# A change to a kernel

A Trainium2 kernel in raw Bass. Each change is traced through the code before it is run; then its result is given, and at the end why.

## The inputs

From the reference program:

~~~python
D_MODEL = 1024
BATCH = 1
SEQ = 256
DEPTH = 1
MIX_W = D_MODEL
HEAD_DIM = 64
ATTN_W = MIX_W // 2
N_ATTN_HEADS = ATTN_W // HEAD_DIM
N_KV_HEADS = 2
KV_W = N_KV_HEADS * HEAD_DIM
WINDOW = 128
BLOCK = 128
RET_W = MIX_W - ATTN_W
N_RET_HEADS = 4
RET_HEAD_DIM = RET_W // N_RET_HEADS
RET_CHUNK = 128
IN_W = ATTN_W + 2 * KV_W + 4 * RET_W
D_FF = 2816
CONV_WIDTH = 3
RMS_EPS = 1e-6
GN_EPS = 1e-6
MASK_VALUE = -1e30
CHUNK = 64
N_HEADS_A = 4
HEAD_DIM_A = 64
WIDTH_A = N_HEADS_A * 2 * HEAD_DIM_A
Q_BLOCK = 128
N_HEADS_B = 8
HEAD_DIM_B = 64
WIDTH_B = N_HEADS_B * HEAD_DIM_B
N_PREV_CHUNKS = 8
REL_CLIP = 128
IN_COLS = 3 * WIDTH_A + 3 * WIDTH_B + 2 * D_MODEL
N_EXPERTS = 32
TOP_K = 4
D_FF_2 = 1024
SWIGLU_ALPHA = 1.702
SWIGLU_LIMIT = 7.0
EXPERT_BLOCK = 128
DEEPNORM_ALPHA = (2 * DEPTH) ** 0.25
DEEPNORM_BETA = (8 * DEPTH) ** -0.25
LN_EPS = 1e-5
_drawn_inputs = setup_inputs
def setup_inputs(seed=0):
    out = dict(first_inputs(seed))
    for name, value in second_inputs(seed + 1).items():
        if name != "x":
            out[name + "_2"] = value
    return out
def setup_inputs(seed=0):
    import zlib
    import numpy as np
    out = dict(_drawn_inputs(seed))
    spreads = {}
    factors = {'mix_post_norm': 2.766,
     'ffn_pre_norm': 2.836,
     'conv_b': 5.997,
     'ffn_post_norm': 4.146,
     'b_gate_2': 8.0,
     'lambda_q1_2': 8.0,
     'lambda_k1_2': 8.0,
     'lambda_q2_2': 64.0,
     'lambda_k2_2': 52.688,
     'subln_w_2': 7.486,
     'rel_bias_2': 8.0,
     'w_branch_b_2': 2.949,
     'ln1_b_2': 2.677,
     'b_router_2': 19.418,
     'b_exp_in_2': 26.366,
     'b_exp_out_2': 8.0,
     'ln2_b_2': 2.85}
    for name, (base, spread) in spreads.items():
        noise = np.random.default_rng([zlib.crc32(name.encode()), seed]).standard_normal(out[name].shape)
        drawn = base * np.exp(spread * noise) if base else spread * noise
        out[name] = __import__('jax').numpy.asarray(drawn.astype(out[name].dtype))
    for name, factor in factors.items():
        out[name] = (out[name] * factor).astype(out[name].dtype)
    return out
~~~

## The kernel

This version passes the check below. Parts that the changes do not touch are left out, as marked.

~~~python
from contextlib import ExitStack
import numpy as np
import concourse.bass as bass
from concourse import mybir
F32 = mybir.dt.float32
BF16 = mybir.dt.bfloat16
I32 = mybir.dt.int32
U32 = mybir.dt.uint32
F32R = mybir.dt.float32r
ALU = mybir.AluOpType
ACT = mybir.ActivationFunctionType
AX = mybir.AxisListType
P = 128
D = 1024
SEQ = 256
T = SEQ // P
KD = D // P
HEAD = 64
RET_HEADS, RET_DIM = 4, 128
F_UP = 2816
NF = F_UP // P
E = 32
FE = 1024
XS = 32
# ... lines 25 to 27 left out
SLOTS = TRIO * XS
PASSES = -(-SEQ // SLOTS)
TURNS = E + -(-SEQ * 4 // SLOTS) + 1
EARLY = 5
GROUPS = (((0, XS),), ((0, 2 * XS),), ((0, 2 * XS), (2 * XS, XS)))
HALF = 512
KEYS = P + 2 * P
NEG = -1e30
RMS_EPS, GN_EPS, LN_EPS = 1e-6, 1e-6, 1e-5
ALPHA = 2.0 ** 0.25
LAM_INIT = 0.8 - 0.6
ALIBI_HEADS, BAND_HEADS = 4, 8
# ... lines 40 to 48 left out
def tables():
# ... lines 50 to 82 left out
    alibi = np.zeros((P, ALIBI_HEADS, KEYS), np.float32)
    for h in range(ALIBI_HEADS):
        slope = 2.0 ** (-8.0 * (h + 1) / ALIBI_HEADS)
        for t, (a, n) in enumerate(((0, P), (P, SEQ))):
            q, k = np.arange(P)[:, None] + P * t, np.arange(n)[None, :]
            alibi[:, h, a:a + n] = np.where(k // 64 <= q // 64, -slope * np.abs(q - k), NEG)
    return {"tab_stay": stay, "tab_mix1": t1, "tab_alibi": alibi}
EVENTS = """
x_in tab_stay_in tab1_in cols_in small_in router_in tab2_in rows_in rows_out toep_in toep_ps toep_ready ln12_in bias_in
# ... lines 92 to 98 stand in the diff
mixed_ps post_ready
hi0 hi1 hi2 hi3 lo0 lo1 lo2 lo3 step0 step1 step2 step3 hT_lo y0_hi y1_hi y0_lo y1_lo m2_hi m2_lo m2_step oD_ready
# ... lines 101 to 107 left out
def program(nc, ins, out):
    x_dram = ins["x"].rearrange("b (t p) d -> p (b t) d", p=P)
    out_dram = out.rearrange("b (t p) d -> p (b t) d", p=P)
    with ExitStack() as ctx:
# ... lines 112 to 118 left out
        def splits(*places):
            with ExitStack() as early:
                return [early.enter_context(nc.sbuf_tensor(name, [P, *shape], dt)) for name, dt, *shape in places]
# ... lines 122 to 126 left out
        big_mem = ctx.enter_context(nc.sbuf_tensor("big_mem", [P, KD * 2 * FE + KD * D], F32))
        late = ctx.enter_context(nc.sbuf_tensor("late", [P, T * D], F32))
        x = ctx.enter_context(nc.sbuf_tensor("x", [P, T, D], F32))
        def sb(name, *shape, dt=F32):
            return ctx.enter_context(nc.sbuf_tensor(name, [P, *shape], dt))
# ... lines 132 to 158 left out
        m2 = carve(big_mem, attn + [
            ("qaT", (4, SEQ)), ("kaT", (4, SEQ)), ("va", (T, HALF)), ("qbT", (4, SEQ)), ("kbT", (4, SEQ)), ("vb", (T, HALF)),
            ("gateT", (16, SEQ)), ("oD", (T, HALF)), ("oaT", (4, SEQ)), ("obT", (4, SEQ)),
            ("junk", (T, P)), ("alibi", (ALIBI_HEADS, KEYS)), ("toep", (BAND_HEADS, SEQ))])
# ... lines 163 to 174 left out
        hT = sb("hT", KD, SEQ)
        mergedT = late[:].rearrange("p (k n) -> p k n", k=KD)
        h1 = h
        last_h = late[:].rearrange("p (t d) -> p t d", t=T)
        bias_parts = moe["bias"].bitcast(BF16).rearrange("p (n z) -> p n z", z=2)[:, 0:2 * FE, 1]
        own = moe["own"].bitcast(BF16)
        aT_all = x[:].rearrange("p t d -> p (t d)")
        back_all = hT[:].rearrange("p k n -> p (k n)").rearrange("p (b n) -> p b n", n=SEQ)
        bc = sb("bc", 4, D)
# ... lines 184 to 187 left out
        lamv = sb("lamv", 4, HEAD)
        subw = sb("subw", P)
# ... lines 190 to 196 stand in the diff
        lg = sb("lg", T, E)
        lg_const = sb("lg_const", 2, E)
# ... lines 199 to 210 left out
        further = sb("further", 2, E + 1, dt=I32)
        key = sb("key", E)
# ... lines 213 to 218 stand in the diff
        tri = stay[:, TRI:TRI + P]
        ones = stay[:, ONES:ONES + P]
        ps = ctx.enter_context(nc.psum_tensor("ps", [P, 8, 512], F32))
        block = ctx.enter_context(nc.Block())
        def both(banks):
            return ps[:, banks:banks + 2, :].rearrange("p a b -> p (a b)")
# ... lines 225 to 233 stand in the diff
            bank, at = (4 + k // 4, k % 4) if t == 0 else ((6, 7, 0, 1)[k // 2], k % 2)
# ... lines 235 to 255 left out
        def _(sp):
            def load(n, src):
                if n >= 3:
                    sp.wait_ge(s[used[n - 3][0]], used[n - 3][1])
# ... lines 260 to 266 stand in the diff
            sp.dma_start(stage[88:96, 1, :], ins["ln1_g_2"][0].rearrange("(f p) -> f p", p=P)).then_inc(s["cols_in"], 16)
            sp.dma_start(stage[96:104, 1, :], ins["ln1_b_2"][0].rearrange("(f p) -> f p", p=P)).then_inc(s["cols_in"], 16)
# ... lines 269 to 298 left out
            for c in range(6):
                if 9 + c == UP + 3:
                    sp.wait_ge(s["lo2"], NF // 2)
                load(9 + c, w_rows("w_down", 4 * c, min(4, NF - 4 * c)))
# ... lines 303 to 309 stand in the diff
            load(26, w_rows("w_branch_b_2", 0, 4))
# ... lines 311 to 337 left out
            with sp.Fori(2, E) as e:
# ... lines 339 to 349 stand in the diff
                pool.wait_ge(s["hi3"], j + 1)
                nc.gpsimd.tensor_tensor(quarter(w_lo, 3), up_slot[1][:, :, 1, :], quarter(w_hi, 3).bitcast(F32), ALU.subtract).then_inc(s["lo3"], 1)
            pool.wait_ge(s["m2_lo"], 2)
            for p in range(2, 40):
                pool.wait_ge(s["m2_hi"], p + 1)
                nc.gpsimd.tensor_tensor(split_piece(w2_lo, p), piece(p), split_piece(w2_hi, p).bitcast(F32), ALU.subtract).then_inc(s["m2_lo"], 1)
            pool.wait_ge(s["branch_ps"], KD)
            nc.gpsimd.memset(moe["bias"], 0.0).then_inc(s["bias_zeroed"], 1)
            nc.gpsimd.memset(moe["gateT"], 0.0).then_inc(s["gateT_zeroed"], 1)
        @block.tensor
# ... lines 360 to 377 stand in the diff
                        last.then_inc(s["tile_ps"], 1)
# ... lines 379 to 508 left out
            def mixed(n, t, lo, hi):
                for k in range(lo, hi):
                    last = mm(ps[:, 2 * t + n, :], m1["catT"][:, k, P * t:P * (t + 1)], cols8[(6 + n) % 3][:, k, :],
                              start=(k == 0), stop=(k == KD - 1))
                return last
# ... lines 514 to 522 left out
            last.then_inc(s["proj_ps"], 1)
            landed(pe, 7)
            for t in range(T):
# ... lines 526 to 535 stand in the diff
# ... lines 536 to 538 left out
            with pe.Fori(0, NF // 2) as j:
                for u in range(2):
                    pe.wait_ge(s[f"conv{u}"], j + 1)
                    for g in range(2):
                        b = 2 * u + g
                        pe.wait_ge(s[f"lo{b}"], j + 1)
                        for k in range(KD):
                            if u == 0 and g == 0 and k % 4 == 0:
                                pe.wait_ge(s["hT_lo"], 3 * KD // 2 + k)
# ... lines 548 to 557 stand in the diff
                    mm(out_t, y_hi[:, k, tok], w_lo[:, b, col], start=False, stop=False)
                    last = mm(out_t, y_lo[:, k, tok], w_hi[:, b, col], start=False, stop=(k == NF - 1))
                return last
            for u in range(2):
                pe.wait_ge(s[f"y{u}_lo"], NF // 2)
            for k in range(NF - 4):
                pe.wait_ge(s[f"lo{k % 4}"], NF // 2 + k // 4 + 1)
                down(k, 0)
# ... lines 566 to 583 stand in the diff
                    last.then_inc(s["toep_ps"], 1)
            pe.wait_ge(s["const_ready"], 1)
# ... lines 586 to 707 left out
            def gather(lo, hi, bank=7):
                for k in range(lo, hi):
                    c = SLOTS * (k % EARLY)
                    for t in range(T):
                        last = mm(ps[:, bank, c:c + SLOTS], h1[:, t, SEQ * (k // 2) + k % 2:SEQ * (k // 2 + 1):2], moe["picks"][:, t, :], start=(t == 0), stop=(t == T - 1))
                if hi in (EARLY, KD):
                    last.then_inc(s["gather_ps"], 1)
# ... lines 715 to 784 left out
            pe.sem_inc(s["combined"], 1)
# ... lines 786 to 791 left out
            base_reg, turn_reg = pe.alloc_register("pe_base"), pe.alloc_register("pe_turn")
            pe.reg_mov(base_reg, 0)
            pe.reg_mov(turn_reg, 0)
            def one_pass(blocks, landed_all, load_next):
# ... lines 796 to 812 left out
# ... lines 813 to 823 stand in the diff
            pe.reg_mov(extra_reg, pe.value_load(further[0:1, 0, 0:1], min_val=0, max_val=TRIO - 1))
            pe.reg_mov(more_reg, pe.value_load(further[0:1, 1, 0:1], min_val=0, max_val=PASSES - 1))
# ... lines 826 to 856 left out
        def _(act):
            run = nc.scalar.activation
            act.dma_start(stage[BGATE:BGATE + 16, 0, :], ins["b_gate_2"][0].rearrange("(f p) -> f p", p=P)).then_inc(s["cols_in"], 16)
            act.dma_start(stage[0:44, 1, :], cw[88:132]).then_inc(s["cols_in"], 16)
# ... lines 861 to 886 stand in the diff
                    if k % each == each - 1:
                        last.then_inc(s["tile_hi"], 1)
            def tile_high2(t):
                for q in range(2):
                    act.wait_ge(s["tile_ps"], 6 + 2 * t + q + 1)
                    run(hT2_hi[:, 4 * q:4 * q + 4, P * t:P * (t + 1)], ps[:, 4 + 2 * t + q, :].rearrange("p (k n) -> p k n", k=4),
                        ACT.Copy).then_inc(s["tile_hi"], 1)
# ... lines 894 to 911 left out
            def values(u):
                b = 4 + 2 * (u % 2)
                act.wait_ge(s["pv_ps"], u + 1)
                if u < 4:
                    run(m1["catT"][:, u, :], ps[:, b, 0:SEQ], ACT.Copy).then_inc(s["pv_out"], 1)
                elif u < 8:
                    head = m2["oD"][:, :, P * (u - 4):P * (u - 3)]
# ... lines 919 to 925 stand in the diff
                if lo <= j - 2 < hi:
# ... lines 927 to 929 left out
                if lo <= j < hi and with_exps:
# ... lines 931 to 938 stand in the diff
            copied(2, two(m1["qT"], 2), ps[:, 1, :])
            act.wait_ge(s["rows_ready"], 1)
            act.dma_start(rows_dram, rows[0:BAND_HEADS, :]).then_inc(s["rows_out"], 16)
# ... lines 942 to 951 left out
            for t in range(T):
                act.wait_ge(s["proj_ps"], 10 + t)
                run(m1["gate"][:, t, :], ps[:, t, :], ACT.Silu).then_inc(s["proj_act"], 1)
            attend(4, 0, 4)
            copied(12, m1["qrT"].rearrange("p a b -> p (a b)"), both(2))
# ... lines 957 to 963 stand in the diff
                u, g = b // 2, b % 2
                act.wait_ge(s[f"up{u}_in"], 32 * j + 32)
                if not isinstance(j, int):
                    act.wait_ge(s[f"step{b}"], j)
                run(quarter(w_hi, b), up_slot[u][:, :, g, :], ACT.Copy).then_inc(s[f"hi{b}"], 1)
# ... lines 969 to 982 stand in the diff
                act.wait_ge(s[f"y{u}"], j + 1)
                for g in range(2):
                    f = 2 * j + u + NF * g
                    last = run(ff["conv"][:, u, g, :], ps[:, 4 + u, SEQ * g:SEQ * (g + 1)], ACT.Identity,
                               bias=cols[:, bass.ds(CBIAS + f, 1)], scale=cols[:, bass.ds(TAP2 + f, 1)])
# ... lines 988 to 1021 left out
            def high(p):
                if p >= 40:
                    return
                if p % 4 == 0:
                    landed(act, 15 + p // 4)
                if p > W2:
                    act.wait_ge(s["m2_step"], p - W2 + 1)
                run(split_piece(w2_hi, p), piece(p), ACT.Copy).then_inc(s["m2_hi"], 1)
            def toep_half(i):
                act.wait_ge(s["toep_ps"], i + 1)
# ... lines 1032 to 1051 stand in the diff
                p = 4 * (n - 15)
# ... lines 1053 to 1088 left out
            for g in range(4):
# ... lines 1090 to 1096 stand in the diff
            for i in range(2):
                for g in range(2):
                    c = KD * g + 4 * i
                    v = m2["gateT"][:, c:c + 4, :].rearrange("p a b -> p (a b)")
                    run(v, v, ACT.Sigmoid).then_inc(s["gates_ready"], 1)
            nc.scalar.preload_act_table(ACT.Sqrt)
            def raw_hT(t, half):
# ... lines 1104 to 1114 stand in the diff
            nc.scalar.preload_act_table(ACT.Exp)
# ... lines 1116 to 1121 left out
            def part(name, at, m):
# ... lines 1123 to 1136 left out
            base_reg, turn_reg = act.alloc_register("act_base"), act.alloc_register("act_turn")
# ... lines 1138 to 1159 left out
            with act.Fori(0, E) as e:
# ... lines 1161 to 1174 left out
                    act.nop()
# ... lines 1176 to 1187 stand in the diff
                dve.wait_ge(chain, links[0])
            def dve_hT(scale):
                for k in (2, 3, 6, 7):
# ... lines 1191 to 1198 stand in the diff
                                           hT_hi[:, k, tok].bitcast(F32), ALU.mult, ALU.subtract).then_inc(s["hT_lo"], 1)
            def tile_low2(t):
                for q in range(2):
                    dve.wait_ge(s["tile_hi"], 6 + 2 * t + q + 1)
# ... lines 1203 to 1244 stand in the diff
                us = usum[:, u, :].rearrange("p (i m t) -> p i m t", i=4, m=2)
                dve.wait_ge(s["scores_ps"], u + 1)
                raw = ps[:, b:b + 2, 0:KEYS]
                if u < 8:
                    bias = m1["tab"][:, MASK1:MASK1 + KEYS] if u < 4 else m2["alibi"][:, u - 4, :]
# ... lines 1250 to 1267 left out
                halves = ((0, P), (P, KEYS))
# ... lines 1269 to 1273 left out
                else:
                    for t, (a, z) in enumerate(halves):
# ... lines 1276 to 1284 stand in the diff
                        last = v.scalar_tensor_tensor(v_head, v_head, r[:, 2 * hd + t:2 * hd + t + 1], subw[:], ALU.mult, ALU.mult)
                last.then_inc(s["oD_ready"], 1)
# ... lines 1287 to 1294 stand in the diff
            dve_hT(PRE1)
            dve.wait_ge(s["proj_ps"], 3)
            v.tensor_copy(m1["kva"], both(2)[:, 0:3 * SEQ]).then_inc(s["kva_ready"], 1)
# ... lines 1298 to 1320 left out
            for r in range(2):
                b = 4 + 2 * r
                dve.wait_ge(s["inner_ps"], r + 1)
# ... lines 1324 to 1330 stand in the diff
                for i in range(4):
                    last = v.bn_stats(bn[:, 6 * i:6 * i + 6], ps[:, b, P * i:P * (i + 1)])
# ... lines 1333 to 1343 stand in the diff
                                           mv[:, 2 * i:2 * i + 1], mv[:, 2 * i + 1:2 * i + 2], ALU.subtract, ALU.mult)
# ... lines 1345 to 1357 left out
            for a in range(2):
                last = v.tensor_reduce(lg_const[:, a, :], weighted[:, a].rearrange("p k e -> p e k"), AX.X, ALU.add)
# ... lines 1360 to 1374 stand in the diff
                dve.sem_inc(s[f"y{u}"], 1)
# ... lines 1376 to 1396 left out
            def y_low(j, u):
                place = lambda parts: parts[:, bass.ds(2 * j + u, 1), :].rearrange("p a b -> p (a b)")
# ... lines 1399 to 1416 left out
            def low(p):
# ... lines 1418 to 1429 stand in the diff
                link(v.tensor_tensor(lamv[:, 2 * i, :], lamv[:, 2 * i, :], lamv[:, 2 * i + 1, :], ALU.mult))
# ... lines 1431 to 1451 left out
            for n in range(3):
                r = slice(E, 2 * E) if n == 0 else slice(2 * E, 3 * E)
                if n == 2:
# ... lines 1455 to 1465 stand in the diff
            link(v.tensor_tensor(lg_const[:, 1, :], lg_const[:, 1, :], brow[:], ALU.add))
# ... lines 1467 to 1596 left out
            with dve.Fori(0, E) as e:
# ... lines 1598 to 1622 left out
# ... lines 1623 to 1629 stand in the diff
        "ln1_b_2", "w_router_2", "b_router_2", "w_exp_in_2", "b_exp_in_2", "w_exp_out_2", "b_exp_out_2", "ln2_g_2", "ln2_b_2"]
def kernel(**inputs):
# ... lines 1632 to 1634 left out
    arrays, ins = {}, {}
    given = {n: np.ascontiguousarray(inputs[n]) for n in _INS}
    for name, a in list(given.items()) + list(tables().items()):
        arrays["in_" + name] = a
        ins[name] = nc.dram_tensor("in_" + name, a.shape, F32, kind="ExternalInput").ap()
# ... lines 1640 to 1643 left out
~~~

## The check

Each version is built for the chip and then run in the instruction-level simulator with its race detector on. The run must end, and the outputs must be finite and agree with the reference within bounds. A version can fail by a data race, a semaphore race, a deadlock, NaN or inf, wrong values, a read of memory that it has not written, or a refusal by the build. The simulator fills memory that was never written with NaN and refuses most reads of bytes that still belong to an earlier tile.

## Change 1, to the kernel above

~~~diff
--- before.py
+++ after.py
@@ -92,7 +92,7 @@
 slot0_in slot1_in slot2_in up0_in up1_in
 own_act own_dve square_ready root_ready
 sq_done h_ready cols_ps cols_ready hT_ps hT_act hT_dve
-h_tile tile_ps tile_hi ffn_ps
+h_tile h_tile_act inv_ready mean_ready eps_ready act_chain tile_ps tile_hi ffn_ps
 proj_ps proj_act kva_ready
 scores_ps biased exps_done probs_ready turn_ps turn_ev pv_ps pv_out
 rot_ready inner_ps decay_ready ret_ps ret_ready
@@ -190,7 +190,8 @@
         brow = sb("brow", E)
         router = sb("router", KD, E)
         rows = sb("rows", ROW)
-        stat = sb("stat", 64)
+        stat = sb("stat", 80)
+        eps = sb("eps", 2)
         bn = sb("bn", 32)
         usum = sb("usum", 12, 16)
         lam = sb("lam", 8)
@@ -213,6 +214,7 @@
         rank = sb("rank", E)
         turns = sb("turns", E + 1)
         order = sb("order", E + 1, dt=I32)
+        MIX_SQ, POST_SQ, FFN_SQ, CENTRED, TOTAL, MEAN = 40, 44, 48, 52, 53, 54
         rows_dram = nc.dram_tensor("rows_dram", (BAND_HEADS, ROW), F32).ap()
         ident = stay[:, IDENT:IDENT + P]
         aeye = stay[:, AEYE:AEYE + P]
@@ -225,9 +227,9 @@
         UP = 8
         def uses(n):
             return len([i for i in range(n % 3, n + 1, 3) if i != UP])
-        used = dict(enumerate([("proj_ps", c) for c in (2, 3, 5, 7, 9, 11)] + [("slot_used", 1), ("mixed_ps", 2), ("lo3", NF // 2)]
+        used = dict(enumerate([("proj_ps", c) for c in (2, 3, 5, 7, 9, 11)] + [("mixed_ps", 3), ("mixed_ps", 4), ("lo3", NF // 2)]
                               + [("lo3", NF // 2 + c) for c in range(1, 6)] + [("lo1", NF // 2 + 6)]
-                              + [("m2_lo", 4 * c) for c in range(1, 11)] + [("branch_ps", KD)] * 2 + [("slot_used", 2)]))
+                              + [("m2_lo", 4 * c) for c in range(1, 11)] + [("branch_ps", KD)] * 2 + [("slot_used", 1)]))
         first_piece = {w2_hi.name: early_piece[:, 0, :], w2_lo.name: early_piece[:, 1, :]}
         PER_BANK = (4, 2)
         def place1(t, k):
@@ -260,7 +262,8 @@
                 kind = rows4 if src.shape[1] <= 4 else cols8
                 dst = kind[n % 3][:, :src.shape[1], :src.shape[2]]
                 sp.dma_start(dst, src).then_inc(s[f"slot{n % 3}_in"], 16)
-            sp.dma_start(x[:], x_dram).then_inc(s["x_in"], 16)
+            for t in range(T):
+                sp.dma_start(x[:, t, :], x_dram[:, t, :]).then_inc(s["x_in"], 16)
             sp.dma_start(stage[0:88, 0, :], cw[0:88]).then_inc(s["cols_in"], 16)
             sp.dma_start(stage[PRE1:PRE1 + 8, 0, :], ins["mix_pre_norm"][0].rearrange("(f p) -> f p", p=P)).then_inc(s["cols_in"], 16)
             sp.dma_start(stage[PRE2:PRE2 + 8, 0, :], ins["ffn_pre_norm"][0].rearrange("(f p) -> f p", p=P)).then_inc(s["cols_in"], 16)
@@ -303,7 +306,7 @@
             for c in range(10):
                 load(15 + c, w_cols("w_in_2", HALF * c, HALF))
                 if c == 2:
-                    sp.wait_ge(s["h_tile"], 2 * T)
+                    sp.wait_ge(s["h_tile"], 3 * T)
                     for i, name in enumerate(("ln1_g_2", "ln1_b_2", "ln2_g_2", "ln2_b_2")):
                         sp.dma_start(bc[:, i, :], ins[name].partition_broadcast(P).rearrange("p a d -> p (a d)")).then_inc(s["ln12_in"], 16)
             load(25, w_rows("w_branch_a_2", 0, 4))
@@ -339,11 +342,14 @@
                 before = sp.value_load(order[0:1, bass.ds(e - 1, 1)], min_val=0, max_val=E - 1)
                 expert(bass.ds(before, 1), sp.value_load(order[0:1, bass.ds(e, 1)], min_val=0, max_val=E - 1))
             for t in range(T):
-                sp.wait_ge(s["final_ready"], t + 1)
-                sp.dma_start(out_dram[:, t, :], last_h[:, t, :]).then_inc(s["out_done"], 16)
-            sp.wait_ge(s["out_done"], 16 * T)
+                for a in range(2):
+                    sp.wait_ge(s["final_ready"], 2 * t + a + 1)
+                    sp.dma_start(out_dram[:, t, HALF * a:HALF * (a + 1)], last_h[:, t, HALF * a:HALF * (a + 1)]).then_inc(s["out_done"], 16)
+            sp.wait_ge(s["out_done"], 16 * 2 * T)
         @block.gpsimd
         def _(pool):
+            nc.gpsimd.memset(eps[:, 0:1], RMS_EPS)
+            nc.gpsimd.memset(eps[:, 1:2], LN_EPS).then_inc(s["eps_ready"], 1)
             pool.wait_ge(s["rows_in"], 16)
             nc.gpsimd.tensor_copy(rows[0:BAND_HEADS, 0:PAD], rows[0:BAND_HEADS, PAD:PAD + 1].broadcast_to([BAND_HEADS, PAD])).then_inc(s["rows_ready"], 1)
             with pool.Fori(0, NF // 2) as j:
@@ -360,18 +366,23 @@
         def _(pe):
             mm = nc.tensor.matmul
             def to_hT():
-                pe.wait_ge(s["h_ready"], 1)
-                for k in range(KD):
-                    for t in range(T):
+                for t in range(T):
+                    pe.wait_ge(s["h_ready"], t + 1)
+                    for k in range(KD):
                         last = nc.tensor.transpose(ps[:, k // 2, 256 * (k % 2) + P * t:256 * (k % 2) + P * (t + 1)],
                                                    h[:, t, P * k:P * (k + 1)], ident)
-                    if k % 2:
-                        last.then_inc(s["hT_ps"], 1)
+                        if k % 2 and t == T - 1:
+                            last.then_inc(s["hT_ps"], 1)
                 pe.wait_ge(s["hT_act"], 4)
                 pe.wait_ge(s["hT_dve"], 4)
             def turn_tile(n, t):
-                pe.wait_ge(s["h_tile"], T * n + t + 1)
                 for k in range(KD):
+                    if n == 0 and k == 0:
+                        pe.wait_ge(s["h_tile"], t + 1)
+                    if n == 0 and k == KD // 2:
+                        pe.wait_ge(s["h_tile_act"], t + 1)
+                    if n == 1 and k % 4 == 0:
+                        pe.wait_ge(s["h_tile"], T + 2 * t + k // 4 + 1)
                     place = place1(t, k) if n == 0 else ps[:, 4 + 2 * t + k // 4, P * (k % 4):P * (k % 4 + 1)]
                     last = nc.tensor.transpose(place, h[:, t, P * k:P * (k + 1)], ident)
                     if k % 4 == 3 or (n == 0 and k % PER_BANK[t] == PER_BANK[t] - 1):
@@ -526,10 +537,8 @@
                 mixed(1, t, 0, 4)
             pe.wait_ge(s["proj_act"], 13)
             for t in range(T):
-                last = mixed(0, t, 4, KD)
-                if t == T - 1:
-                    last.then_inc(s["slot_used"], 1)
-                mixed(1, t, 4, KD).then_inc(s["mixed_ps"], 1)
+                for n in range(2):
+                    mixed(n, t, 4, KD).then_inc(s["mixed_ps"], 1)
             for t in range(T):
                 turn_tile(0, t)
             def three(out, hi, lo, x_hi, x_lo, start, stop):
@@ -548,10 +557,10 @@
                             last = three(ps[:, 4 + u, SEQ * g:SEQ * (g + 1)], quarter(w_hi, b)[:, k, :], quarter(w_lo, b)[:, k, :],
                                          hT_hi[:, k, :], hT_lo[:, k, :], k == 0, k == KD - 1)
                         last.then_inc(s[f"step{b}"], 1)
-            def down(k, t):
+            def down(k, t, halves=range(2)):
                 b = k % 4
                 tok = slice(P * t, P * (t + 1))
-                for n in range(2):
+                for n in halves:
                     col = slice(HALF * n, HALF * (n + 1))
                     out_t = ps[:, 2 * t + n, :]
                     mm(out_t, y_hi[:, k, tok], w_hi[:, b, col], start=(k == 0), stop=False)
@@ -566,18 +575,18 @@
                 down(k, 1).then_inc(s[f"step{k % 4}"], 1)
             for u in range(2):
                 pe.wait_ge(s[f"y{u}_lo"], NF // 2 + 1)
-            for k in range(NF - 4, NF):
-                pe.wait_ge(s[f"lo{k % 4}"], NF // 2 + k // 4 + 1)
-                last = down(k, 0)
-            last.then_inc(s["ffn_ps"], 1)
-            for k in range(NF - 4, NF):
-                last = down(k, 1)
-            last.then_inc(s["ffn_ps"], 1)
+            for t in range(T):
+                for n in range(2):
+                    for k in range(NF - 4, NF):
+                        if t == 0 and n == 0:
+                            pe.wait_ge(s[f"lo{k % 4}"], NF // 2 + k // 4 + 1)
+                        last = down(k, t, [n])
+                    last.then_inc(s["ffn_ps"], 1)
             pe.wait_ge(s["fold_ready"], 1)
             mm(ps[:, 7, 0:2 * E], ones, lg_const[:].rearrange("p a e -> p (a e)"), start=True, stop=True).then_inc(s["fold_ps"], 1)
             turn_tile(1, 0)
             pe.wait_ge(s["toep_in"], 16)
-            pe.wait_ge(s["post_ready"], 2 * T)
+            pe.wait_ge(s["post_ready"], 3 * T)
             for i in range(4):
                 last = mm(ps[:, i, :], stay[:, FLIP:FLIP + P], toep_flipped[:, 2 * i:2 * i + 2, :], start=True, stop=True)
                 if i % 2:
@@ -813,11 +822,10 @@
                 gather(EARLY, EARLY + 1)
                 pe.wait_ge(s["aT_ready"], base + len(blocks))
                 second(blocks, landed_all)
-                gather(EARLY + 1, EARLY + 2)
+                gather(EARLY + 1, KD)
                 for b, (at, m) in enumerate(blocks):
                     pe.wait_ge(s["y_ready"], base + b + 1)
                     combine(b, at, m, base + b)
-                gather(EARLY + 2, KD)
                 pe.reg_add(base_reg, base_reg, len(blocks))
                 pe.reg_add(turn_reg, turn_reg, 1)
             extra_reg, more_reg, next_extra, next_more = (pe.alloc_register("pe_" + z) for z in ("extra", "more", "next_extra", "next_more"))
@@ -861,26 +869,33 @@
             act.dma_start(stage[44:88, 1, :], ins["conv_b"][0].rearrange("(f p) -> f p", p=P)).then_inc(s["cols_in"], 16)
             act.dma_start(stay[:], ins["tab_stay"]).then_inc(s["tab_stay_in"], 16)
             nc.scalar.preload_act_table(ACT.Sqrt)
-            roots = [0]
-            def root(place):
-                roots[0] += 1
-                act.wait_ge(s["square_ready"], roots[0])
-                run(place, place, ACT.Sqrt).then_inc(s["root_ready"], 1)
-            def norm_roots():
-                for t in range(T):
-                    root(bn[:, 16 * t + 13:16 * t + 14])
-            def squares(src, n):
-                for t in range(T):
-                    last = run(h[:, t, :], src(t), ACT.Square, accum_out=stat[:, 2 * n + t:2 * n + t + 1])
-                    last.then_inc(s["sq_done"], 1)
-                root(stat[:, 2 * n:2 * n + 2])
+            links, squares, given = [0], [0], [0]
+            def own(ins_):
+                links[0] += 1
+                ins_.then_inc(s["act_chain"], 1)
+                act.wait_ge(s["act_chain"], links[0])
+            def square(src, junk, col, mean=None):
+                squares[0] += 1
+                bias = 0.0 if mean is None else stat[:, mean:mean + 1]
+                run(junk, src, ACT.Square, bias=bias, accum_out=stat[:, col:col + 1]).then_inc(s["sq_done"], 1)
+                act.wait_ge(s["sq_done"], squares[0])
+            def root(place, n, eps_col):
+                run(place, place, ACT.Sqrt, scale=1.0 / n, bias=eps[:, eps_col:eps_col + 1]).then_inc(s["root_ready"], 1)
+            def root_of_two(a):
+                run(stat[:, a + 1:a + 2], stat[:, a + 1:a + 2], ACT.Sqrt, scale=1.0 / D, bias=stat[:, a:a + 1]).then_inc(s["root_ready"], 1)
+            def with_eps(a):
+                own(run(stat[:, a:a + 1], stat[:, a:a + 1], ACT.Identity, scale=1.0 / D, bias=eps[:, 0:1]))
+            def root_given(place, eps_col):
+                given[0] += 1
+                act.wait_ge(s["square_ready"], given[0])
+                root(place, 1, eps_col)
             def act_hT(scale):
                 for k in (0, 1, 4, 5):
                     act.wait_ge(s["hT_ps"], k // 2 + 1)
                     run(hT[:, k, :], ps[:, k // 2, SEQ * (k % 2):SEQ * (k % 2 + 1)], ACT.Copy, scale=cols[:, scale + k:scale + k + 1]).then_inc(s["hT_act"], 1)
-            def tile_high(t):
+            def tile_high(t, part=range(KD)):
                 each = PER_BANK[t]
-                for k in range(KD):
+                for k in part:
                     if k % each == 0:
                         act.wait_ge(s["tile_ps"], 2 * t + k // each + 1)
                     last = run(hT_hi[:, k, P * t:P * (t + 1)], place1(t, k), ACT.Copy, scale=cols[:, PRE2 + k:PRE2 + k + 1])
@@ -919,7 +934,7 @@
                     run(head, ps[:, b, 0:SEQ].rearrange("p (t d) -> p t d", t=T), ACT.Copy).then_inc(s["pv_out"], 1)
                     act.wait_ge(s["pv_out"], u + 1)
                     for t in range(T):
-                        run(m2["junk"][:, t, :], head[:, t, :], ACT.Square, accum_out=stat[:, 32 + 2 * (u - 4) + t:33 + 2 * (u - 4) + t]).then_inc(s["sq_done"], 1)
+                        square(head[:, t, :], m2["junk"][:, t, :], 32 + 2 * (u - 4) + t)
                 else:
                     run(m2["obT"][:, u - 8, :], ps[:, b, 0:SEQ], ACT.Copy).then_inc(s["pv_out"], 1)
             def attend(j, lo, hi, with_exps=True):
@@ -931,8 +946,13 @@
                     exps(j)
             def two(buf, a):
                 return buf[:, a:a + 2, :].rearrange("p a b -> p (a b)")
+            act.wait_ge(s["eps_ready"], 1)
             act.wait_ge(s["x_in"], 16)
-            squares(lambda t: x[:, t, :], 0)
+            square(x[:, 0, :], h[:, 0, :], 0)
+            root(stat[:, 0:1], D, 0)
+            given[0] += 1
+            act.wait_ge(s["square_ready"], given[0])
+            root(stat[:, 1:2], D, 0)
             act.wait_ge(s["cols_ready"], 1)
             act_hT(PRE1)
             copied(1, two(m1["qT"], 0), ps[:, 0, :])
@@ -957,7 +977,7 @@
             attend(5, 0, 4)
             copied(13, m1["krT"].rearrange("p a b -> p (a b)"), both(2))
             for r in range(2):
-                root(stat[:, 17 + 8 * r:24 + 8 * r:2])
+                root_given(stat[:, 17 + 8 * r:24 + 8 * r:2], 0)
             copied(14, m1["catT"][:, 4:8, :].rearrange("p (r a) b -> p r (a b)", r=2), ps[:, 5:8:2, :])
             nc.scalar.preload_act_table(ACT.Sqrt)
             def high_up(j, b):
@@ -969,14 +989,23 @@
             for q in range(4):
                 high_up(0, q)
             for t in range(T):
-                act.wait_ge(s["mixed_ps"], t + 1)
-                run(h[:, t, :], both(2 * t), ACT.Square, accum_out=stat[:, 2 + t:3 + t]).then_inc(s["sq_done"], 1)
-                root(stat[:, 2 + t:3 + t])
+                for n in range(2):
+                    act.wait_ge(s["mixed_ps"], 2 * t + n + 1)
+                    square(ps[:, 2 * t + n, :], h[:, t, HALF * n:HALF * (n + 1)], MIX_SQ + 2 * t + n)
+                    if n == 0:
+                        with_eps(MIX_SQ + 2 * t)
+                root_of_two(MIX_SQ + 2 * t)
                 if t == 1:
-                    tile_high(0)
-                act.wait_ge(s["post_ready"], t + 1)
-                run(h[:, t, :], x[:, t, :], ACT.Square, accum_out=stat[:, 4 + t:5 + t]).then_inc(s["sq_done"], 1)
-                root(stat[:, 4 + t:5 + t])
+                    tile_high(0, range(4))
+                for n in range(2):
+                    act.wait_ge(s["post_ready"], 2 * t + n + 1)
+                    square(x[:, t, HALF * n:HALF * (n + 1)], h[:, t, HALF * n:HALF * (n + 1)], POST_SQ + 2 * t + n)
+                    if n == 0:
+                        with_eps(POST_SQ + 2 * t)
+                root_of_two(POST_SQ + 2 * t)
+                act.wait_ge(s["inv_ready"], t + 1)
+                run(h[:, t, HALF:D], x[:, t, HALF:D], ACT.Copy, scale=stat[:, POST_SQ + 2 * t + 1:POST_SQ + 2 * t + 2]).then_inc(s["h_tile_act"], 1)
+            tile_high(0, range(4, KD))
             tile_high(1)
             def affine(j, u):
                 act.wait_ge(s[f"step{2 * u + 1}"], j + 1)
@@ -1032,20 +1061,28 @@
                 run(m2["toep"][:, 4 * i:4 * i + 4, :].rearrange("p h k -> p (h k)"), both(2 * i), ACT.Copy).then_inc(s["toep_ready"], 1)
             high(0)
             nc.scalar.preload_act_table(ACT.Sqrt)
-            for t in range(T):
-                act.wait_ge(s["ffn_ps"], t + 1)
-                run(h[:, t, :], both(2 * t), ACT.Square, accum_out=stat[:, 6 + t:7 + t]).then_inc(s["sq_done"], 1)
-                root(stat[:, 6 + t:7 + t])
-                if t == 1:
-                    act.wait_ge(s["fold_ps"], 1)
-                    run(lg_const[:].rearrange("p a e -> p (a e)"), ps[:, 7, 0:2 * E], ACT.Copy).then_inc(s["const_ready"], 1)
-                    act.dma_start(m2["alibi"], ins["tab_alibi"]).then_inc(s["tab2_in"], 16)
-                    act.wait_ge(s["post_ready"], 2 * T)
-                    tile_high2(0)
-                root(bn[:, 16 * t + 13:16 * t + 14])
+            def ffn_square(t, n):
+                act.wait_ge(s["ffn_ps"], 2 * t + n + 1)
+                square(ps[:, 2 * t + n, :], h[:, t, HALF * n:HALF * (n + 1)], FFN_SQ + 2 * t + n)
+                if n == 0:
+                    with_eps(FFN_SQ + 2 * t)
+                else:
+                    root_of_two(FFN_SQ + 2 * t)
+            ffn_square(0, 0)
+            ffn_square(0, 1)
+            ffn_square(1, 0)
+            act.wait_ge(s["mean_ready"], 1)
+            square(h[:, 0, :], hT[:, 0:4, :].rearrange("p a b -> p (a b)"), CENTRED, MEAN)
+            root(stat[:, CENTRED:CENTRED + 1], D, 1)
+            ffn_square(1, 1)
+            act.wait_ge(s["fold_ps"], 1)
+            run(lg_const[:].rearrange("p a e -> p (a e)"), ps[:, 7, 0:2 * E], ACT.Copy).then_inc(s["const_ready"], 1)
+            act.dma_start(m2["alibi"], ins["tab_alibi"]).then_inc(s["tab2_in"], 16)
+            tile_high2(0)
+            high(1)
+            root_given(bn[:, 29:30], 1)
             toep_half(0)
             tile_high2(1)
-            high(1)
             toep_half(1)
             high(2)
             def chunk(n, copy):
@@ -1090,7 +1127,7 @@
                 chunk(21 + g, gates(g))
                 attend(9 + g, 4, 12, False)
                 if g == 1:
-                    root(stat[:, 32:40])
+                    root(stat[:, 32:40], P, 1)
             copied(15, m2["oaT"].rearrange("p a b -> p (a b)"), both(0))
             attend(13, 4, 12)
             act.wait_ge(s["proj_act"], 33)
@@ -1104,11 +1141,11 @@
                 act.wait_ge(s["hT_ps"], 4 + 2 * t + half + 1)
                 run(hT[:, 4 * half:4 * half + 4, P * t:P * (t + 1)], ps[:, 4 + 2 * t + half, :].rearrange("p (k n) -> p k n", k=4),
                     ACT.Copy).then_inc(s["hT_act"], 1)
-            root(bn[:, 13:14])
+            root_given(bn[:, 13:14], 1)
             raw_hT(0, 0)
             raw_hT(0, 1)
             raw_hT(1, 0)
-            root(bn[:, 29:30])
+            root_given(bn[:, 29:30], 1)
             raw_hT(1, 1)
             act.wait_ge(s["part_ps"], 1)
             run(moe["part"], ps[:, 4, 0:SEQ], ACT.Copy).then_inc(s["part_ready"], 1)
@@ -1176,12 +1213,20 @@
                 act.nop()
                 act.wait_ge(s["order_ready"], 1)
                 act.reg_mov(cur_reg, act.value_load(order[0:1, bass.ds(e + 1, 1)], min_val=0, max_val=E))
-            norm_roots()
+            nc.scalar.preload_act_table(ACT.Sqrt)
+            every = act.snap(base_reg, min_val=1, max_val=2 * TURNS)
+            act.wait_ge(s["combined"], 2 * every + 1)
+            spent = hT[:].rearrange("p k n -> p (k n)")
+            own(run(spent[:, 0:D], both(2), ACT.Copy, accum_out=stat[:, TOTAL:TOTAL + 1]))
+            own(run(stat[:, MEAN:MEAN + 1], stat[:, TOTAL:TOTAL + 1], ACT.Copy, scale=-1.0 / D))
+            root_given(bn[:, 13:14], 1)
+            square(both(2), spent[:, D:2 * D], CENTRED, MEAN)
+            root(stat[:, CENTRED:CENTRED + 1], D, 1)
         @block.vector
         def _(dve):
             v = nc.vector
             chain = ctx.enter_context(nc.semaphore("dve_chain"))
-            links, powers = [0], [0]
+            links, powers, taken = [0], [0], [0]
             def link(ins_):
                 links[0] += 1
                 ins_.then_inc(chain, 1)
@@ -1191,8 +1236,8 @@
                     dve.wait_ge(s["hT_ps"], k // 2 + 1)
                     src = ps[:, k // 2, SEQ * (k % 2):SEQ * (k % 2 + 1)]
                     v.tensor_scalar(hT[:, k, :], src, cols[:, scale + k:scale + k + 1], None, ALU.mult).then_inc(s["hT_dve"], 1)
-            def tile_low(t):
-                for k in range(KD):
+            def tile_low(t, part=range(KD)):
+                for k in part:
                     dve.wait_ge(s["tile_hi"], 2 * t + k // PER_BANK[t] + 1)
                     tok = slice(P * t, P * (t + 1))
                     v.scalar_tensor_tensor(hT_lo[:, k, tok], place1(t, k), cols[:, PRE2 + k:PRE2 + k + 1],
@@ -1203,42 +1248,29 @@
                     four = (slice(4 * q, 4 * q + 4), slice(P * t, P * (t + 1)))
                     v.tensor_tensor(hT_lo[:, four[0], four[1]], ps[:, 4 + 2 * t + q, :].rearrange("p (k n) -> p k n", k=4),
                                     hT2_hi[:, four[0], four[1]].bitcast(F32), ALU.subtract).then_inc(s["hT_lo"], 1)
-            def power(dst, src, scale, eps):
+            def inverted(place):
                 powers[0] += 1
-                v.tensor_scalar(dst, src, scale, eps, ALU.mult, ALU.add).then_inc(s["square_ready"], 1)
                 dve.wait_ge(s["root_ready"], powers[0])
-                link(v.reciprocal(dst, dst))
-            def rms_h(n, sq):
+                link(v.reciprocal(place, place))
+            def given(ins_):
+                taken[0] += 1
+                ins_.then_inc(s["square_ready"], 1)
+                dve.wait_ge(s["square_ready"], taken[0])
+            def gained(sq, t, n, vec):
                 dve.wait_ge(s["sq_done"], sq)
-                r = stat[:, 2 * n:2 * n + 2]
-                power(r, r, 1.0 / D, RMS_EPS)
-                for t in range(T):
-                    last = v.tensor_scalar(h[:, t, :], x[:, t, :], stat[:, 2 * n + t:2 * n + t + 1], None, ALU.mult)
-                last.then_inc(s["h_ready"], 1)
-            def squared(place, scale, eps):
-                powers[0] += 1
-                v.tensor_scalar(place, place, scale, eps, ALU.mult, ALU.add).then_inc(s["square_ready"], 1)
-                return powers[0]
-            def inverted(place, n):
-                dve.wait_ge(s["root_ready"], n)
-                link(v.reciprocal(place, place))
-            def normed(n, t, vec):
-                r = stat[:, n + t:n + t + 1]
-                inverted(r, squared(r, 1.0 / D, RMS_EPS))
-                link(v.scalar_tensor_tensor(h[:, t, :], both(2 * t), r, bc[:, vec, :], ALU.mult, ALU.mult))
-            def layer_norm(dst, src, g, b, ready, before, between=lambda t: None):
-                for t in range(T):
-                    before(t)
-                    mv, st = bn[:, 16 * t + 12:16 * t + 14], bn[:, 16 * t:16 * t + 12].rearrange("p (a c) -> p a c", a=2)
-                    for a in range(2):
-                        last = v.bn_stats(st[:, a, :], src(t)[:, HALF * a:HALF * (a + 1)])
-                    link(last)
-                    link(v.bn_aggr(mv, bn[:, 16 * t:16 * t + 12]))
-                    taken = squared(mv[:, 1:2], 1.0, LN_EPS)
-                    between(t)
-                    inverted(mv[:, 1:2], taken)
-                    link(v.scalar_tensor_tensor(dst[:, t, :], src(t), mv[:, 0:1], bc[:, g, :], ALU.subtract, ALU.mult))
-                    v.scalar_tensor_tensor(dst[:, t, :], dst[:, t, :], mv[:, 1:2], bc[:, b, :], ALU.mult, ALU.add).then_inc(ready, 1)
+                cut = slice(HALF * n, HALF * (n + 1))
+                return v.tensor_tensor(h[:, t, cut], ps[:, 2 * t + n, :], bc[:, vec, cut], ALU.mult)
+            def moments(src, t):
+                mv, st = bn[:, 16 * t + 12:16 * t + 14], bn[:, 16 * t:16 * t + 12].rearrange("p (a c) -> p a c", a=2)
+                for a in range(2):
+                    last = v.bn_stats(st[:, a, :], src[:, HALF * a:HALF * (a + 1)])
+                link(last)
+                given(v.bn_aggr(mv, bn[:, 16 * t:16 * t + 12]))
+                return mv[:, 0:1], mv[:, 1:2]
+            def scaled(dst, src, r, b, ready):
+                for a in range(2):
+                    cut = slice(HALF * a, HALF * (a + 1))
+                    v.scalar_tensor_tensor(dst[:, cut], src[:, cut], r, bc[:, b, cut], ALU.mult, ALU.add).then_inc(ready, 1)
             def softmax(u):
                 b = 4 + 2 * (u % 2)
                 sc = m1["score"][:, u % 2, :].rearrange("p (m c) -> p m c", m=2)
@@ -1276,9 +1308,8 @@
                         last = v.tensor_tensor(sc[:, :, a:z], sc[:, :, a:z], us[:, 3, :, t:t + 1].broadcast_to([P, 2, z - a]), ALU.mult)
                 last.then_inc(s["probs_ready"], 1)
             def diff_out():
-                dve.wait_ge(s["sq_done"], 8 + 8)
                 r = stat[:, 32:32 + 2 * ALIBI_HEADS]
-                power(r, r, 1.0 / P, LN_EPS)
+                inverted(r)
                 for hd in range(ALIBI_HEADS):
                     for t in range(T):
                         v_head = m2["oD"][:, t, P * hd:P * (hd + 1)]
@@ -1287,8 +1318,11 @@
             def attend(j, lo, hi):
                 if lo <= j < hi:
                     softmax(j)
-            dve.wait_ge(s["x_in"], 16)
-            rms_h(0, 2)
+            dve.wait_ge(s["x_in"], 16 * T)
+            given(v.scalar_tensor_tensor(h[:, 1, :], x[:, 1, :], 1.0, x[:, 1, :], ALU.mult, ALU.mult, accum_out=stat[:, 1:2]))
+            for t in range(T):
+                inverted(stat[:, t:t + 1])
+                v.tensor_scalar(h[:, t, :], x[:, t, :], stat[:, t:t + 1], None, ALU.mult).then_inc(s["h_ready"], 1)
             dve.wait_ge(s["cols_ps"], 1)
             v.tensor_copy(cols[:], ps[:, 4, 0:NCOL]).then_inc(s["cols_ready"], 1)
             dve.wait_ge(s["cols_ready"], 1)
@@ -1324,7 +1358,7 @@
                 dec = m1["tab"][:, DECAY:DECAY + RET_HEADS * KEYS].rearrange("p (h c) -> p h c", h=RET_HEADS)
                 v.tensor_tensor(m1["inner"][:, 2 * r:2 * r + 2, :], ps[:, b:b + 2, 0:KEYS], dec[:, 2 * r:2 * r + 2, :], ALU.mult).then_inc(s["decay_ready"], 1)
             dve.wait_ge(s["proj_act"], 10)
-            mvs, taken = [stat[:, 16 + 8 * r:24 + 8 * r] for r in range(2)], []
+            mvs = [stat[:, 16 + 8 * r:24 + 8 * r] for r in range(2)]
             for r in range(2):
                 b = 4 + 2 * r
                 dve.wait_ge(s["ret_ps"], r + 1)
@@ -1333,11 +1367,10 @@
                 link(last)
                 for i in range(4):
                     last = v.bn_aggr(mvs[r][:, 2 * i:2 * i + 2], bn[:, 6 * i:6 * i + 6])
-                link(last)
-                taken.append(squared(mvs[r][:, 1:8:2], 1.0, GN_EPS))
+                given(last)
             for r in range(2):
                 b, mv = 4 + 2 * r, mvs[r]
-                inverted(mv[:, 1:8:2], taken[r])
+                inverted(mv[:, 1:8:2])
                 for i in range(4):
                     t, m = i // 2, i % 2
                     last = v.tensor_scalar(m1["ret"][:, t, P * (2 * r + m):P * (2 * r + m + 1)], ps[:, b, P * i:P * (i + 1)],
@@ -1360,15 +1393,22 @@
             link(last)
             v.tensor_copy(router[:], weighted[:, 0]).then_inc(s["fold_ready"], 1)
             for t in range(T):
-                dve.wait_ge(s["sq_done"], 3 + 2 * t)
-                normed(2, t, 0)
-                v.tensor_tensor(x[:, t, :], x[:, t, :], h[:, t, :], ALU.add).then_inc(s["post_ready"], 1)
+                gained(2 + 4 * t, t, 0, 0)
+                link(gained(3 + 4 * t, t, 1, 0))
+                r = MIX_SQ + 2 * t + 1
+                inverted(stat[:, r:r + 1])
+                for n in range(2):
+                    cut = slice(HALF * n, HALF * (n + 1))
+                    v.scalar_tensor_tensor(x[:, t, cut], h[:, t, cut], stat[:, r:r + 1], x[:, t, cut], ALU.mult, ALU.add).then_inc(s["post_ready"], 1)
                 if t == 1:
-                    tile_low(0)
-                dve.wait_ge(s["sq_done"], 4 + 2 * t)
-                r = stat[:, 4 + t:5 + t]
-                power(r, r, 1.0 / D, RMS_EPS)
-                v.tensor_scalar(h[:, t, :], x[:, t, :], r, None, ALU.mult).then_inc(s["h_tile"], 1)
+                    tile_low(0, range(4))
+                r = POST_SQ + 2 * t + 1
+                powers[0] += 1
+                dve.wait_ge(s["root_ready"], powers[0])
+                v.reciprocal(stat[:, r:r + 1], stat[:, r:r + 1]).then_inc(s["inv_ready"], 1)
+                dve.wait_ge(s["inv_ready"], t + 1)
+                v.tensor_scalar(h[:, t, 0:HALF], x[:, t, 0:HALF], stat[:, r:r + 1], None, ALU.mult).then_inc(s["h_tile"], 1)
+            tile_low(0, range(4, KD))
             tile_low(1)
             for u in range(2):
                 dve.sem_inc(s[f"conv{u}"], 1)
@@ -1418,12 +1458,30 @@
                 dve.wait_ge(s["m2_hi"], p + 1)
                 v.tensor_tensor(split_piece(w2_lo, p), piece(p), split_piece(w2_hi, p).bitcast(F32), ALU.subtract).then_inc(s["m2_lo"], 1)
             low(0)
-            def ffn_in(t):
-                dve.wait_ge(s["sq_done"], 7 + t)
-                normed(6, t, 1)
-                v.tensor_tensor(h[:, t, :], x[:, t, :], h[:, t, :], ALU.add).then_inc(s["post_ready"], 1)
-                dve.wait_ge(s["post_ready"], T + t + 1)
-            layer_norm(h, lambda t: h[:, t, :], 2, 3, s["h_tile"], ffn_in, lambda t: tile_low2(0) if t else None)
+            gained(10, 0, 0, 1)
+            gained(11, 0, 1, 1).then_inc(s["post_ready"], 1)
+            dve.wait_ge(s["post_ready"], 2 * T + 1)
+            r = stat[:, FFN_SQ + 1:FFN_SQ + 2]
+            inverted(r)
+            link(v.scalar_tensor_tensor(h[:, 0, :], h[:, 0, :], r, x[:, 0, :], ALU.mult, ALU.add, accum_out=stat[:, TOTAL:TOTAL + 1]))
+            v.tensor_scalar(stat[:, MEAN:MEAN + 1], stat[:, TOTAL:TOTAL + 1], -1.0 / D, None, ALU.mult).then_inc(s["mean_ready"], 1)
+            dve.wait_ge(s["mean_ready"], 1)
+            centred = hT[:, 4:KD, :].rearrange("p a b -> p (a b)")
+            v.scalar_tensor_tensor(centred, h[:, 0, :], stat[:, MEAN:MEAN + 1], bc[:, 2, :], ALU.add, ALU.mult)
+            gained(12, 1, 0, 1)
+            r = stat[:, CENTRED:CENTRED + 1]
+            inverted(r)
+            scaled(h[:, 0, :], centred, r, 3, s["h_tile"])
+            gained(14, 1, 1, 1).then_inc(s["post_ready"], 1)
+            dve.wait_ge(s["post_ready"], 2 * T + 2)
+            r = stat[:, FFN_SQ + 3:FFN_SQ + 4]
+            inverted(r)
+            link(v.scalar_tensor_tensor(h[:, 1, :], h[:, 1, :], r, x[:, 1, :], ALU.mult, ALU.add))
+            mean, r = moments(h[:, 1, :], 1)
+            link(v.scalar_tensor_tensor(h[:, 1, :], h[:, 1, :], mean, bc[:, 2, :], ALU.subtract, ALU.mult))
+            inverted(r)
+            scaled(h[:, 1, :], h[:, 1, :], r, 3, s["h_tile"])
+            tile_low2(0)
             tile_low2(1)
             low(1)
             for i in range(2):
@@ -1455,11 +1513,14 @@
                     dve.wait_ge(s["bias_split"], 2)
                 rest = moe["bias"][r, 0:2 * FE]
                 v.tensor_tensor(rest, rest, bias_parts[r, :], ALU.subtract).then_inc(s["bias_split"], 1)
-            def mixed_in(t):
+            for t in range(T):
                 dve.wait_ge(s["out_ps"], t + 1)
                 v.scalar_tensor_tensor(x[:, t, :], h[:, t, :], ALPHA, both(2 * t), ALU.mult, ALU.add).then_inc(s["x_tile"], 1)
                 dve.wait_ge(s["x_tile"], t + 1)
-            layer_norm(h1, lambda t: x[:, t, :], 0, 1, s["h1_ready"], mixed_in)
+                mean, r = moments(x[:, t, :], t)
+                link(v.scalar_tensor_tensor(h1[:, t, :], x[:, t, :], mean, bc[:, 0, :], ALU.subtract, ALU.mult))
+                inverted(r)
+                v.scalar_tensor_tensor(h1[:, t, :], h1[:, t, :], r, bc[:, 1, :], ALU.mult, ALU.add).then_inc(s["h1_ready"], 1)
             dve.wait_ge(s["const_ready"], 1)
             shift = ssum[:, 6:8]
             link(v.tensor_tensor(shift, bn[:, 12:32:16], bn[:, 13:32:16], ALU.mult))
@@ -1623,7 +1684,14 @@
                 dve.nop()
                 dve.reg_mov(cur_reg, following_e)
             every = dve.snap(base_reg, min_val=1, max_val=2 * TURNS)
-            layer_norm(last_h, lambda t: both(2 * t), 2, 3, s["final_ready"], lambda t: dve.wait_ge(s["combined"], 2 * every + 1))
+            dve.wait_ge(s["combined"], 2 * every + 1)
+            mean, r = moments(both(0), 0)
+            link(v.scalar_tensor_tensor(last_h[:, 0, :], both(0), mean, bc[:, 2, :], ALU.subtract, ALU.mult))
+            inverted(r)
+            scaled(last_h[:, 0, :], last_h[:, 0, :], r, 3, s["final_ready"])
+            inverted(stat[:, CENTRED:CENTRED + 1])
+            link(v.scalar_tensor_tensor(last_h[:, 1, :], both(2), stat[:, MEAN:MEAN + 1], bc[:, 2, :], ALU.add, ALU.mult))
+            scaled(last_h[:, 1, :], last_h[:, 1, :], stat[:, CENTRED:CENTRED + 1], 3, s["final_ready"])
 _INS = ["x", "mix_pre_norm", "w_in", "attn_sinks", "w_out", "mix_post_norm", "ffn_pre_norm", "w_up", "conv_w", "conv_b",
         "w_down", "ffn_post_norm", "ln_in_g_2", "ln_in_b_2", "w_in_2", "b_gate_2", "lambda_q1_2", "lambda_k1_2",
         "lambda_q2_2", "lambda_k2_2", "subln_w_2", "rel_bias_2", "w_branch_a_2", "w_branch_b_2", "w_out_2", "ln1_g_2",
~~~

### Trace

1. The hunks in diff order.
- Events: adds `h_tile_act inv_ready mean_ready eps_ready act_chain`.
- `stat` grows from 64 to 80 columns, `eps` gets 2, and six column constants 40..54 appear.
- `used`: entries 6 and 7 become `mixed_ps` 3 and 4; the last `slot_used` goes from 2 to 1.
- SP: `x` loads in two DMAs, both on `x_in`; `h_tile` wait 3T; output stored in halves.
- Pool: two memsets of `eps`.
- PE: `to_hT` runs t outermost; `turn_tile` waits by half; `mixed_ps` and `ffn_ps` count per (t, n); `post_ready` wait 3T; gathers 6 and 7 precede `combine`.
- ACT: new `square`, `root`, `root_of_two`, `with_eps`, `own`; split `tile_high`; FFN order changed; a `post_ready` wait removed; the final norm of tile 1 uses ACT.
- DVE: `given`, `gained`, `moments`, `scaled` replace the norm helpers; `hT` serves as scratch.

2. Do the `root_ready` numbers match? ACT order: x 1, 2; retention 3, 4; mix 0, post 0, mix 1, post 1 are 5..8; ffn 0 is 9, CENTRED 10, ffn 1 is 11, bn29 12, diff 13, ln1 14 and 15, final 16 and 17. DVE consumes in that order, its bare `powers[0] += 1` covering 6 and 8. They agree.

3. `square_ready`: DVE gives x1 = 1, retention 2 and 3, ffn tile 1 = 4, ln1 5 and 6, final 7. ACT takes 1, 2, 3, 4, 5, 6, 7. Equal.

4. `sq_done`: x0 1; t=0 mix 2, 3 and post 4, 5; t=1 mix 6, 7 and post 8, 9; ffn 10, 11, 12; CENTRED 13; ffn(1,1) 14. `gained(2 + 4 * t, ...)` gives 2, 3 and 6, 7; later calls use 10, 11, 12, 14. Correct.

5. x loads. SP issues `for t in range(T): sp.dma_start(x[:, t, :], x_dram[:, t, :]).then_inc(s["x_in"], 16)` with no wait between. ACT does `act.wait_ge(s["x_in"], 16)` and then `square(x[:, 0, :], h[:, 0, :], 0)`. Is 16 reached only by the first DMA? The Trainium skill's DMA page states that each of up to 16 engines posts its own +1, that the engines finish independently, and that two DMAs in flight on one semaphore can let a wait for the first pass early, filled by the second's increments. With 128 partitions k is 16: for example, 12 from tile 0 plus 4 from tile 1 make 16 while four engines' partitions of x0 have not landed. Sharing SP's queue does not order completion. Nothing printed between the wait and the square closes it. DVE's `16 * T` wait is the full total and is sound; ACT's partial wait is not. Before the change one DMA gave 16 and one wait took 16. This is a wait that different increments can meet.

6. Start of the norm. DVE squares x1 into h1 with `accum_out` in `stat[:, 1:2]`; ACT squares x0 into h0. DVE overwrites h0 after `root_ready` 1, which follows ACT's wait on its own square. `to_hT` waits `h_ready` t+1 and signals four banks at t=1, giving `hT_ps` 1..4 as before.

7. `eps`: the second memset alone signals. Each Q7 core takes instructions in FIFO order, so its completion on all cores covers the first. ACT waits `eps_ready` before any root. Closed.

8. Mix norm. `with_eps` makes `ss0/D + eps`, self-waited through `act_chain`; `root_of_two` adds `ss1/D`. Junk halves in h precede `gained` by `sq_done`. x halves are updated, then squared after `post_ready` 2t+n+1. DVE writes h low, ACT writes h high after `inv_ready`. PE waits `h_tile` t+1 at k=0 and `h_tile_act` t+1 at k=4. For slots 6 and 7, the last t=1 matmuls are the third and fourth `mixed_ps`, matching `used`.

9. Can `tile_high(0, range(4))` hang at t=1? It needs `tile_ps` 1, from PE after `h_tile` 1, which DVE gives in t=0. No cycle. Tile 1's transposes reuse banks 0 and 1 only after `h_tile` 2, by which time tile 0's reads there are done.

10. FFN norm. `h_tile` becomes 3, 4 for tile 0 and 5, 6 for tile 1; `turn_tile(1, t)` waits 3, 4, 5, 6, and SP's wait of 6 covers the last use of `bc`. `post_ready` is 4 after mix, then 5 and 6; PE's wait of 6 protects banks 0..3, whose last reader is `gained(14, ...)`. Junk `hT[:, 0:4]` and `centred` in `hT[:, 4:KD]` are 1024 columns each and disjoint.

11. The removed `act.wait_ge(s["post_ready"], 2 * T)` stood before `tile_high2(0)`. What did it protect? That call reads banks 4 and 5 and writes `hT2_hi`, whose place is left out. The old `post_ready` marked DVE's last read of x; now `x[:, 1, :]` is read after `post_ready` 6, and ACT's `tile_high2(0)` needs only transposes of tile 0. If `hT2_hi` lies over x, this is a race. The deciding line is left out, so it remains a suspicion.

12. Final norm. DVE works on banks 0 and 1 while ACT works on 2 and 3, both after `combined`; DVE touches banks 2 and 3 only after `root_ready` 17. `final_ready` counts 1..4, matching SP. The earlier gathers change PE order, but their reader's waits are left out. The name `own` now shadows the outer tensor inside the ACT function; no printed ACT line uses the tensor.

13. Weighing. The counts agree and no cycle shows. The fault on printed lines is the `x_in` wait of 16 against two unordered DMAs of 16, and it lies at the very start of the run. Step 11 would be met later and depends on an unseen placement. The main uncertainty is whether the detector treats same-queue DMA increments as ordered. The forecast is a semaphore race on `x_in`.

Verdict before the run: it fails with a semaphore race (chance of passing: 22 in 100).

### Result

The version failed with a semaphore race.

~~~text
SemaphoreRace: Activation (I-3201) waits for semaphore $100 x_in >= 16, which can be met by SP (I-52) (incremented it to 16) and also by SP (I-53) (incremented it to 32): on hardware the wait may pass after either.
~~~

## Trying a fix

Step 5 found it: Activation's `x_in` >= 16 can be met by either load, SP I-52 (tile 0) or I-53 (tile 1), which carry it to 16 and 32. Tile 1 needs a semaphore of its own; DVE then waits 16 on each. Both loads stay in flight.

~~~diff
--- before.py
+++ after.py
@@ -93,5 +93,5 @@
 own_act own_dve square_ready root_ready
 sq_done h_ready cols_ps cols_ready hT_ps hT_act hT_dve
-h_tile h_tile_act inv_ready mean_ready eps_ready act_chain tile_ps tile_hi ffn_ps
+h_tile h_tile_act inv_ready mean_ready eps_ready act_chain x1_in tile_ps tile_hi ffn_ps
 proj_ps proj_act kva_ready
 scores_ps biased exps_done probs_ready turn_ps turn_ev pv_ps pv_out
@@ -264,5 +264,5 @@
                 sp.dma_start(dst, src).then_inc(s[f"slot{n % 3}_in"], 16)
             for t in range(T):
-                sp.dma_start(x[:, t, :], x_dram[:, t, :]).then_inc(s["x_in"], 16)
+                sp.dma_start(x[:, t, :], x_dram[:, t, :]).then_inc(s[("x_in", "x1_in")[t]], 16)
             sp.dma_start(stage[0:88, 0, :], cw[0:88]).then_inc(s["cols_in"], 16)
             sp.dma_start(stage[PRE1:PRE1 + 8, 0, :], ins["mix_pre_norm"][0].rearrange("(f p) -> f p", p=P)).then_inc(s["cols_in"], 16)
@@ -1319,5 +1319,6 @@
                 if lo <= j < hi:
                     softmax(j)
-            dve.wait_ge(s["x_in"], 16 * T)
+            dve.wait_ge(s["x_in"], 16)
+            dve.wait_ge(s["x1_in"], 16)
             given(v.scalar_tensor_tensor(h[:, 1, :], x[:, 1, :], 1.0, x[:, 1, :], ALU.mult, ALU.mult, accum_out=stat[:, 1:2]))
             for t in range(T):
~~~

Each semaphore now receives one DMA's 16, so ACT's wait means tile 0 and DVE's pair means both tiles. The new risks are one more semaphore against the 256 on the core, of which some are reserved, and a left-out wait for 32 on `x_in`; neither seems likely. The removed `post_ready` wait of step 11 could still surface, since the place of `hT2_hi` is left out. On balance a pass is more likely than not. Chance of passing: 73 in 100.

The patched version read memory that it had not written, or went out of bounds.

~~~text
RuntimeError: Attempt to read data for sbuf tensor x (id: 19) accessed memory that's potentially conflicting with
  - hT2_hi (line 121, 
~~~

### A second try, on top of the first

The run shows the `x_in` fault gone and another, hidden behind it, exposed. The message is cut after `hT2_hi (line 121, `, but names a read of `x` in bytes that `hT2_hi` shares, the suspicion of step 11. ACT's `tile_high2(0)` writes `hT2_hi` once tile 0 is transposed, after `h_tile` 3 and 4. DVE gives those before its last use of `x`, the addition of `x[:, 1, :]` following `post_ready` 6 and `root_ready` 11. The change removed the wait for that use. A count of 6 in `post_ready` would not do: it precedes the addition. The addition is linked, and `moments` then raises `square_ready` to 4, which ACT awaits in `root_given(bn[:, 29:30], 1)`. Placing `tile_high2(0)` after that call needs no new signal; `tile_high2(1)` already follows it.

~~~diff
--- before.py
+++ after.py
@@ -1079,7 +1079,7 @@
             run(lg_const[:].rearrange("p a e -> p (a e)"), ps[:, 7, 0:2 * E], ACT.Copy).then_inc(s["const_ready"], 1)
             act.dma_start(m2["alibi"], ins["tab_alibi"]).then_inc(s["tab2_in"], 16)
-            tile_high2(0)
             high(1)
             root_given(bn[:, 29:30], 1)
+            tile_high2(0)
             toep_half(0)
             tile_high2(1)
~~~

Every write of `hT2_hi` now follows `square_ready` 4, hence DVE's last read of `x` in this phase. No cycle arises: that count needs `root_ready` 11, which ACT gives earlier, and DVE's `tile_low2(0)` comes after `moments`. All counts and their order stay. The remaining risk is a third fault in left-out lines, such as the gathers' readers or the `hT` scratch, which this stop could have hidden. Chance of passing: 77 in 100.

The patched version passed the check.

The run confirms both repairs together; the patched version was not run on a chip. The second patch cures the overlap on `x`, though `square_ready` 4 comes after `bn_stats` and `bn_aggr`, a little later than the addition itself. ACT's `tile_high2(0)` therefore gives up its overlap with tile 1's addition and moments. No run tested the move of `tile_high2(0)` without the split semaphores.

## Why change 1 failed

The Trainium skill's DMA page gives the first rule: the engines of a DMA finish independently and each adds 1, so with two DMAs in flight on one semaphore a count can be full before the first has landed. Before the change one DMA loaded x, and 16 was its full total.

The second rule concerns memory that two tensors share: an engine other than the old one's reader may write the new tensor only after a signal that follows the old one's last read. Before the change `act.wait_ge(s["post_ready"], 2 * T)` gave that, because the addition reading x raised `post_ready` itself. The change moved `post_ready` to `gained`, ahead of the addition, and dropped the wait.

By the skill's rule a chip could read stale partitions of x too (not run); message and skill agree.

The trace in hindsight. The forecast was right about the first failure, which step 5 decided. Step 5 miscounts one thing that its finding does not rest on: before the change ACT and DVE each waited for 16 on `x_in`, so two waits took it, not one. Recounted: `root_ready` 17, `square_ready` 7, `sq_done` 14 up to the FFN, `h_tile` 6 and `post_ready` 6 all agree.

Step 11's suspicion, which rested on the unprinted place of `hT2_hi`, was borne out by the run after the first patch: `hT2_hi` does share bytes with x, so the failing version held a second fault. The printed part of the message names no reading instruction; that the read is the addition of `x[:, 1, :]` is inferred from the order of the printed lines. Step 13 was right that it would be met later. The patched version orders those writes through step 3's fourth `square_ready`.

The first result settles step 13's doubt: the detector does not treat the increments of these two DMAs on one queue as ordered.

To carry over. When one DMA is split into several on the same semaphore so that a consumer can start early, check every wait below the new total: unless the increments that such a wait does not count are ordered after the wait, or after the increments that it counts, each piece waited for separately needs its own semaphore. When a change removes a wait, find which earlier accesses it ordered, and check that something else still orders them.
